# A change to a kernel

A Trainium2 kernel in raw Bass. Each change is traced through the code before it is run; then its result is given, and at the end why.

## The inputs

From the reference program:

~~~python
D_MODEL = 1024
BATCH = 1
SEQ = 256
DEPTH = 2
HEAD_DIM = 64
POOL_WIDTH = D_MODEL // 4
POOL_WINDOWS = (2, 4, 8, 16)
N_POOL_GROUPS = len(POOL_WINDOWS)
POOL_GC = POOL_WIDTH // N_POOL_GROUPS
ATTN_WIDTH = D_MODEL - POOL_WIDTH
N_ATTN_HEADS = ATTN_WIDTH // HEAD_DIM
DIL_PATTERNS = ((128, 1), (512, 4), (2048, 16))
HEADS_PER_PATTERN = N_ATTN_HEADS // len(DIL_PATTERNS)
ROT_DIM = HEAD_DIM // 4
ROPE_THETA = 500000.0
BLK = 128
D_FF = 4 * D_MODEL
PLE_DIM = 256
EPS = 1e-6
DEPTH_2 = 1
GRID_W = 64
CTX_LEN = 256
DN_HEADS = 4
DN_DK = 128
DN_DV = 128
DN_KEY = DN_HEADS * DN_DK
DN_VAL = DN_HEADS * DN_DV
DN_CONV = 3
CHUNK = 64
SC_WIDTH = 512
SC_CONV = 3
FN_GROUPS = 4
FN_GROUP_DIM = 128
FN_WIDTH = FN_GROUPS * FN_GROUP_DIM
N_BRANCH = 3
D_FF_2 = ((8 * D_MODEL // 3 + 255) // 256) * 256
IN_SIZES = (2 * DN_KEY + DN_VAL, DN_VAL, 4 * DN_HEADS, 3 * SC_WIDTH, FN_WIDTH)
N_IN = 2 * DN_KEY + DN_VAL + DN_VAL + 4 * DN_HEADS + 3 * SC_WIDTH + FN_WIDTH
def setup_inputs(seed=0):
    out = dict(first_inputs(seed))
    for name, value in second_inputs(seed + 1).items():
        if name != "x":
            out[name + "_2"] = value
    return out
def setup_inputs(seed=0):
    import zlib
    import numpy as np
    out = dict(_drawn_inputs(seed))
    spreads = {}
    factors = {'norm1': 4.89,
     'pool_scale': 5.317,
     'norm3': 200.0,
     'ctx_2': 34.408,
     'c_ctx_2': 52.512,
     'norm1_g_2': 6.743,
     'dn_onorm_g_2': 178.795,
     'b_gate_2': 8.0,
     'norm2_g_2': 64.0,
     'final_g_2': 28.112,
     'norm2': 7.203,
     'dn_a_log_2': 3.393,
     'dn_dt_bias_2': 3.375,
     'w_fn_out_2': 3.956}
    for name, (base, spread) in spreads.items():
        noise = np.random.default_rng([zlib.crc32(name.encode()), seed]).standard_normal(out[name].shape)
        drawn = base * np.exp(spread * noise) if base else spread * noise
        out[name] = jnp.asarray(drawn.astype(out[name].dtype))
    for name, factor in factors.items():
        out[name] = (out[name] * factor).astype(out[name].dtype)
    return out
~~~

## The kernel

This version passes the check below. Parts that the changes do not touch are left out, as marked.

~~~python
from contextlib import ExitStack
import numpy as np
import concourse.bass as bass
from concourse import mybir
F32 = mybir.dt.float32
F32R = mybir.dt.float32r
I32 = mybir.dt.int32
ALU = mybir.AluOpType
ACT = mybir.ActivationFunctionType
AX = mybir.AxisListType
P = 128
T = 256
# ... lines 13 to 15 left out
DEPTH = 2
HEAD = 64
# ... lines 18 to 20 left out
ROT = HEAD // 4
THETA = 500000.0
FF = 4096
FF2 = 2816
DN_H = 4
GRID_W = 64
# ... lines 27 to 32 stand in the diff
PI_A = 6.28125
PI_B = 0.0019350051879882812
PI_C = float(TWO_PI - PI_A - PI_B)
RAW = 4
PIECES = 4
CH = 2048
# ... lines 39 to 43 left out
SSQ2_AT = 3
LATE_MODS = 8
ROPE_MOVES = 16 * 4
def const_columns():
    at, out = 0, {}
    for name, width in (
# ... lines 50 to 56 stand in the diff
        at += width
    return out, at
def const_tables():
    cols, total = const_columns()
    a = np.zeros((P, total), np.float64)
    def put(name, v):
        s, w = cols[name]
        a[:, s:s + w] = v
    p = np.arange(P)[:, None]
    f = np.arange(P)[None, :]
    put("ident", p == f)
    put("ones", 1.0)
    half = ROT // 2
    inv = np.zeros((P, 1))
    for m in range(P):
        d = m % HEAD
        if d < ROT:
            inv[m, 0] = (-1.0 if d < half else 1.0) * np.float32(THETA) ** np.float32(-2.0 * (d % half) / ROT)
    put("inv_freq", inv)
# ... lines 76 to 78 left out
    mask = np.zeros((P, 3, 384))
    for g, (window, dil) in enumerate(GROUPS):
        for qt in range(TT):
            k = np.arange(P * (qt + 1))[None, :]
            dist = p + P * qt - k
            ok = (dist >= 0) & (dist % dil == 0) & (dist // dil <= window // dil)
            mask[:, g, P * qt:P * qt + k.size] = np.where(ok, 0.0, -BIG)
    put("mask", mask.reshape(P, -1))
    t = np.arange(T)
    cnt = np.zeros((P, 2, T))
    for i in range(2):
        for h in range(2):
            cnt[HEAD * h:HEAD * (h + 1), i] = 1.0 / np.minimum(t + 1, POOL_WINDOWS[2 * i + h])
    put("inv_cnt", cnt.reshape(P, -1))
    put("cum0", p <= f)
    put("cum1", p >= f)
    put("up0", np.where(f >= p, BIG, -BIG))
    put("up1", np.where(f <= p, BIG, -BIG))
# ... lines 97 to 106 stand in the diff
    ang = TWO_PI * ((p * f) % P) / P
    put("dft_ch", np.concatenate([np.cos(ang), np.sin(ang)], 1) / np.sqrt(P))
    return a.astype(np.float32)
LAYER_VECS = (("norm1", KT), ("norm2", KT), ("norm3", KT), ("pool_scale", 2))
LV = sum(n for _, n in LAYER_VECS)
TILE_A = (("final_norm", KT), ("norm1_g_2", KT), ("norm2_g_2", KT), ("final_g_2", KT),
# ... lines 113 to 115 left out
    out, at = {}, DEPTH * LV
# ... lines 117 to 138 left out
CTX_TOLD = dict(ba=1, ba2=1, sq=2, kn=2, rs=2, g=1, gcol=1, ecol_tok=2, bcol=1, tg=4,
                dl=0, el=4, A=4, P=2, T=2, XI=2, X=2 * LEVELS, Z=2 * (LEVELS - 1), N=2 * (LEVELS - 1), T2=2 * (LEVELS - 2),
                vb=4, kd=4, uw=4, vnew=2, state=4)
class Banks:
    def __init__(self, full, free):
        self.full, self.free = full, free
# ... lines 145 to 200 left out
    for at, entry in ((0, ("mod", 2 * j)), (1, ("mod", 2 * j + 1)), (1, ("modr", j)), (2, ("modc", j))):
# ... lines 202 to 212 left out
class Stream:
    def __init__(self):
        self.chunks, self.at, self.split, self.direct = [], {}, {}, {}
    def add(self, name, src, n=CH, direct=False):
        self.at[name] = len(self.chunks)
# ... lines 218 to 220 left out
    def slot(self, name):
# ... lines 222 to 226 left out
    def pieces(self, name, half=0):
# ... lines 228 to 232 left out
def two_blocks(nc, a, out):
    K, NK = const_columns()
    V, ROWS_A, NV = vec_columns()
    with ExitStack() as ctx:
# ... lines 237 to 239 left out
        def S(name):
            if name not in sems:
                sems[name] = ctx.enter_context(nc.semaphore(name))
            return sems[name]
# ... lines 244 to 270 left out
        ps = [ctx.enter_context(nc.psum_tensor(f"bank{b}", [P, 512], F32)) for b in range(8)]
# ... lines 272 to 287 left out
        def col(name, i=0, n=1):
            s = K[name][0] + i
            return kt[:, s:s + n]
        def vcol(name, i=0):
            return vec[:, V[name] + i:V[name] + i + 1]
        ident, ones = col("ident", 0, P), col("ones", 0, P)
        eps_col, lnq_col = col("eps"), col("ln_q")
        A = Arena()
# ... lines 296 to 302 left out
        g_A = A(4, 512)
        g_X = A(4, 512)
        g_T = A(4, 512)
# ... lines 306 to 392 left out
        def split_hi(act, name, halves=(0, 1)):
            n = st.width(name)
            for half in halves:
                slot = st.piece(name, half)
                if name == (0, 0) and half == 0:
                    act.wait_ge(S("first_half"), 16)
                elif name == (0, 0) or half == 0:
                    act.wait_ge(landed[st.slot(name)], st.loads(name))
# ... lines 401 to 403 left out
                nc.scalar.activation(whi[:, slot, 0:n], raw[:, st.slot(name), n * half:n * (half + 1)],
                                     ACT.Copy).then_inc(hi_ready, 1)
        def split_lo(dve, name, halves=(0, 1)):
            n = st.width(name)
            for half in halves:
                slot = st.piece(name, half)
                dve.wait_ge(hi_ready, st.pieces(name, half))
                nc.vector.tensor_tensor(wlo[:, slot, 0:n], raw[:, st.slot(name), n * half:n * (half + 1)],
                                        whi[:, slot, 0:n].bitcast(F32), ALU.subtract).then_inc(lo_ready, 1)
# ... lines 413 to 420 left out
        def project(pe, name, out_tile, kts, act_hi, act_lo, wait_act=None, first=True, last=True):
# ... lines 422 to 424 left out
            for half in range(2):
                slot = st.piece(name, half)
# ... lines 427 to 440 left out
        def project_wide(pe, name, two_banks, wait_act=None):
            for half in range(2):
                slot = st.piece(name, half)
# ... lines 444 to 459 left out
        def project_rows(pe, name, first_bank, hi, lo, first, last, half_way):
            for half in range(2):
                slot = st.piece(name, half)
# ... lines 463 to 481 left out
        def project_whole(pe, name, bank, act):
            pe.wait_ge(landed[st.slot(name)], st.loads(name))
# ... lines 484 to 489 left out
        def project_tokens(pe, name, bank):
            for half in range(2):
                slot = st.piece(name, half)
# ... lines 493 to 505 left out
        def all_heads(v):
            return v.unsqueeze(1).broadcast_to([P, DN_H, v.shape[1]])
        def h4(v):
            return v.rearrange("p (h n) -> p h n", h=DN_H)
        def pair(b):
            return ps[b][:, :].rearrange("p (m t) -> p m t", m=2)
        def chunk_of(g):
            return g // 2, g % 2
        class Delta:
            def __init__(self, small, sil, ktok, vtok, g_a, g_x, g_t, scr, g_kb, rs):
# ... lines 516 to 520 left out
                self.z_sm = small[:, 256:1280].rearrange("p (g n) -> p g n", g=2)
# ... lines 522 to 524 left out
                self.vb = flat[:, 2048:3072].rearrange("p (g n) -> p g n", g=2)
                self.kb = g_kb
                self.ktok, self.vtok, self.A, self.X, self.T, self.scr, self.rs = ktok, vtok, g_a, g_x, g_t, scr, rs
            def beta_of(self, g):
                d, n = chunk_of(g)
                return self.ba_beta[:, n, 4 * d:4 * d + 4]
# ... lines 531 to 548 stand in the diff
        def in_blocks(x, l):
            return x.rearrange("p (n s b) -> p n s b", s=2, b=1 << l)
# ... lines 551 to 557 stand in the diff
        ctx_tiles = [("k", 0), ("k", 1), ("v", 0), ("v", 1)]
        lat_tiles = [("q", 0), ("q", 1)] + ctx_tiles
        def conv_middle(x, b, tile):
            for m in range(2):
                ins = nc.scalar.activation(x[:, tile + m, :], ps[b][:, T * m:T * (m + 1)], ACT.Identity,
                                           scale=vcol("dn_conv_w_2", 12 + tile + m))
            return ins
        def conv_sides(dve, x, b, tile, row):
# ... lines 566 to 571 left out
            for m in range(2):
                y, z = view(x[:, tile + m, :]), view(ps[b][:, T * m:T * (m + 1)])
                ins = nc.vector.scalar_tensor_tensor(y[:, :, 0:row - 1], z[:, :, 1:row],
# ... lines 575 to 578 left out
        def ba_rows_sum(b, terms):
            for i, (k, x) in enumerate(terms):
                at, w = 32 * (i % 4), w_ba_row[:, 16 * k:16 * k + 32]
                mm = nc.tensor.matmul(ps[b][at:at + 32, 0:T], w, x, start=i < 4, stop=i >= len(terms) - 4,
                                      skip_group_check=True)
# ... lines 584 to 590 left out
        def act_ba_rows(act, part, rows):
            b = banks.wait_full(act, f"{part}_ba_rows")
            nc.scalar.activation(rows[:, 0:T], ps[b][:, 0:T], ACT.Copy).then_inc(banks.free[b], 1)
# ... lines 594 to 605 left out
        def pe_delta(pe, part, d_, take, fill):
            lat = part == "lat"
            told = lambda name, n: (S("dn_" + name), n + (CTX_TOLD[name] if lat else 0))
            C = lambda use: banks.claim(pe, f"{part}_{use}", take())
            F = banks.filled
            q_n, k_n, v_n, scr, z_sm = d_.q, d_.k, d_.v, d_.scr, d_.z_sm
            g_A, g_X, g_T = d_.A, d_.X, d_.T
            fill("ba")
            for i in range(4 if lat else 2):
                pe.wait_ge(*told("sq", i + 1))
                b = C(f"l2{i}")
                F(nc.tensor.matmul(ps[b][:, :], ones, scr[i % 2], start=True, stop=True), b)
            pe.wait_ge(*told("g", 1))
# ... lines 619 to 626 left out
            for n in range(TT):
                pe.wait_ge(*told("kn", 2))
# ... lines 629 to 639 left out
            def row_sums(g):
                d, n = chunk_of(g)
                pe.wait_ge(*told("tg", g + 1))
# ... lines 643 to 651 left out
            for i, g in enumerate(BY_CHUNK):
# ... lines 653 to 655 left out
                if d == 0:
                    b = C(f"kk{g}")
                    for hh in range(DN_H):
# ... lines 659 to 661 left out
                if lat and d == 0:
# ... lines 663 to 665 left out
                    for hh in range(DN_H):
                        mm = nc.tensor.matmul(ps[b][:, P * hh:P * (hh + 1)], k_n[:, hh, P * n:P * (n + 1)],
                                              q_n[:, hh, P * n:P * (n + 1)], start=True, stop=True)
                    F(mm, b)
                if not lat and i < 3:
                    row_sums(BY_CHUNK[i + 1])
                fill(f"T{i}")
            fill("P")
            for n in range(TT):
# ... lines 675 to 690 stand in the diff
                    pe.wait_ge(*told("Z", 2 * (lv - 1) + n + 1))
                    if lv > 1:
                        pe.wait_ge(*told("T2", 2 * (lv - 2) + n + 1))
                    else:
# ... lines 695 to 724 stand in the diff
            for step in range(2):
                for d in range(2):
                    g = group_of(d, step)
                    if lat or step == 1:
                        if step == 1:
                            pe.wait_ge(*told("state", d + 1))
                        elif lat:
                            pe.wait_ge(S("dn_state"), 4)
                        pe.wait_ge(*told("uw", 4))
                        b = C(f"ws{step}{d}")
                        for hh in range(DN_H):
                            mm = nc.tensor.matmul(ps[b][:, P * hh:P * (hh + 1)], h4(g_T[:, g, :])[:, hh, :],
                                                  state[:, d, hh, :], start=True, stop=True)
                        F(mm, b)
                for d in range(2):
                    g = group_of(d, step)
                    vnew = h4(g_A[:, g, :])
                    pe.wait_ge(*told("uw", 4))
                    if lat or step == 1:
                        ns += 1
                        pe.wait_ge(*told("vnew", ns))
# ... lines 746 to 756 left out
                    if step == 0 or not lat:
                        pe.wait_ge(*told("kd", 4))
# ... lines 759 to 780 left out
        def act_delta(act, part, d_, fill, settle=None):
            lat = part == "lat"
            told = lambda name, n: (S("dn_" + name), n + (CTX_TOLD[name] if lat else 0))
            W = lambda use: banks.wait_full(act, f"{part}_{use}")
            bank = lambda use: banks.bank(f"{part}_{use}")
            free = lambda ins, b: ins.then_inc(banks.free[b], 1)
            ktok, vtok, scr, rs = d_.ktok, d_.vtok, d_.scr, d_.rs
            g_A, g_X, g_T = d_.A, d_.X, d_.T
# ... lines 789 to 791 left out
            act.wait_ge(*told("ba", 1))
# ... lines 793 to 799 left out
            for i in range(4 if lat else 2):
                b = W(f"l2{i}")
                if i >= 1:
                    act.wait_ge(*(told("kn", i) if not lat else told("kn", i - 2) if i > 2 else (S("lat_qn"), i)))
# ... lines 804 to 812 left out
            act.wait_ge(*told("gcol", 1))
# ... lines 814 to 826 left out
            def decay(i):
# ... lines 828 to 832 left out
                for hh in range(DN_H):
                    ins = nc.scalar.activation(el[:, hh, :], ps[b][:, P * hh:P * (hh + 1)], ACT.Exp,
                                               bias=gcol[:, g, hh:hh + 1], scale=-1.0)
                free(ins, b)
# ... lines 837 to 839 left out
            for i, g in enumerate(BY_CHUNK):
                if lat:
                    b = W(f"grow{g}")
                    nc.scalar.activation(g_q[:, g, :], ps[b][:, :], ACT.Exp).then_inc(S("lat_egrow"), 1)
                    act.wait_ge(*told("dl", i + 1))
                    el = scr[1 + i % 2]
                    nc.scalar.activation(el, el, ACT.Exp, scale=-1.0).then_inc(S("dn_el"), 1)
                    act.wait_ge(S("lat_du"), i + 1)
                    nc.scalar.activation(g_dec[:, g, :], g_dec[:, g, :], ACT.Exp).then_inc(S("lat_eu"), 1)
                elif i < 3:
                    decay(i + 1)
# ... lines 851 to 857 stand in the diff
                for hh in range(DN_H):
                    ins = nc.scalar.activation(h4(to)[:, hh, :], of[:, hh, :], ACT.Copy, scale=cols[:, hh:hh + 1])
                return ins
            def keys_decayed(g):
                by_head(d_.kd[:, g, :], ktok[:, g % 2], kd_col[:, g, :]).then_inc(S("dn_kd"), 1)
            def values_rated(g):
                if g in (1, 2):
                    by_head(d_.kb[:, g % 2, :], ktok[:, g % 2], d_.bg_col[:, g, :])
                by_head(d_.vb[:, g % 2, :], vtok[:, g % 2], d_.beta_of(g))
                act.drain().then_inc(S("dn_vb"), 1)
            for lv in range(1, LEVELS):
                fill(f"z{lv}")
                if not lat and lv < 3:
                    keys_decayed(2 * lv - 2)
                    keys_decayed(2 * lv - 1)
# ... lines 873 to 881 stand in the diff
                fill(f"x{lv}")
                fill(f"t{lv}")
            for g in range(4):
                b = W(f"u{g}")
                free(nc.scalar.activation(g_A[:, g, :], ps[b][:, :], ACT.Copy), b)
                if lat or g in (1, 2):
                    b = W(f"w{g}")
                    free(nc.scalar.activation(g_T[:, g, :], ps[b][:, :], ACT.Copy), b)
# ... lines 890 to 904 left out
        def dve_delta(dve, part, d_, fill):
            lat = part == "lat"
            told = lambda name, n: (S("dn_" + name), n + (CTX_TOLD[name] if lat else 0))
            W = lambda use: banks.wait_full(dve, f"{part}_{use}")
            bank = lambda use: banks.bank(f"{part}_{use}")
            free = lambda ins, b: ins.then_inc(banks.free[b], 1)
            sil, scr, rs, z_sm = d_.sil, d_.scr, d_.rs, d_.z_sm
            g_A, g_X, g_T = d_.A, d_.X, d_.T
            ba_beta, ba_g, ba_t1, ba_t2 = d_.ba_beta, d_.ba_g, d_.ba_t1, d_.ba_t2
            gcol, gtot, kd_col, bg_col, eg_col, et_col = d_.gcol, d_.gtot, d_.kd_col, d_.bg_col, d_.eg_col, d_.et_col
            beta_of, x_new, t_new = d_.beta_of, d_.x_new, d_.t_new
# ... lines 916 to 939 left out
            dve.wait_ge(*told("ba2", 1))
# ... lines 941 to 949 left out
            for i in range(nq):
                v = sil[:, first + 2 * i:first + 2 * i + 2, :]
                dve.wait_ge(*told("rs", i + 1))
# ... lines 953 to 957 left out
            both = ps[b][:, 0:32].rearrange("p (s g c) -> p s g c", s=2, g=4)
# ... lines 959 to 963 left out
            dve.wait_ge(*told("ecol_tok", 1))
# ... lines 965 to 968 left out
            def key_products(i, g):
                d, n = chunk_of(g)
                b = W(f"kk{n}")
                dve.wait_ge(*told("el", i + 1))
                for hh in range(DN_H):
                    one = slice(P * hh, P * (hh + 1))
                    ins = nc.vector.scalar_tensor_tensor(g_A[:, g, one], ps[b][:, one], beta_of(g)[:, hh:hh + 1],
                                                         scr[1 + i % 2][:, one], ALU.mult, ALU.mult)
                if d == 1:
                    free(ins, b)
                dve.drain().then_inc(S("dn_A"), 1)
            def sibling_parts(n):
                if n == 0:
# ... lines 982 to 991 stand in the diff
                if not lat:
                    if i == 0:
                        key_products(0, g)
                    if i < 3:
                        key_products(i + 1, BY_CHUNK[i + 1])
# ... lines 997 to 1002 left out
                free(nc.vector.tensor_tensor(h4(scr[0]), h4(ps[b][:, :]), per_head(gcol[:, g, :]), ALU.subtract), b)
                dve.drain()
                nc.vector.tensor_tensor(h4(scr[1 + i % 2]), h4(scr[0]), all_heads(col(f"lo{d}", 0, P)), ALU.max).then_inc(
                    S("dn_dl"), 1)
                nc.vector.tensor_tensor(h4(g_dec[:, g, :]), h4(scr[0]), all_heads(col(f"up{d}", 0, P)),
# ... lines 1008 to 1011 left out
                ins = nc.vector.tensor_tensor(g_dec[:, g, :], ps[b][:, :], g_dec[:, g, :], ALU.mult)
                if d == 1:
                    free(ins, b)
                dve.drain().then_inc(S("lat_attn"), 1)
                fill(f"T{i}")
            fill("P")
# ... lines 1018 to 1041 stand in the diff
                    if lv < LEVELS - 1:
                        inverse_t(lv, n)
                    if lat:
                        inverse_x(lv, n)
                fill(f"x{lv}")
                for n in range(0 if lat else TT):
# ... lines 1048 to 1052 left out
            for step in range(2):
                for d in range(2):
                    g = group_of(d, step)
                    if lat or step == 1:
                        b = W(f"ws{step}{d}")
                        dve.wait_ge(*told("uw", 4))
                        free(nc.vector.tensor_tensor(g_A[:, g, :], g_A[:, g, :], ps[b][:, :], ALU.subtract), b)
                        dve.drain().then_inc(S("dn_vnew"), 1)
                for d in range(2):
# ... lines 1062 to 1071 left out
                    if step == 0 or not lat:
# ... lines 1073 to 1076 left out
                        else:
                            nc.vector.tensor_tensor(st, st, per_head(et_col[:, g, :]), ALU.mult)
                            dve.drain()
                            free(nc.vector.tensor_tensor(st, st, h4(ps[b][:, :]), ALU.add), b)
# ... lines 1081 to 1083 left out
        def pool_delta(pool, part, d_):
            lat = part == "lat"
            told = lambda name, n: (S("dn_" + name), n + (CTX_TOLD[name] if lat else 0))
            g_v = nc.gpsimd
            g_A, g_X, g_T = d_.A, d_.X, d_.T
            pool.wait_ge(*(told("g", 1) if lat else told("kn", 1)))
            for g in range(4):
                d, n = chunk_of(g)
                rates = per_head(d_.ba_g[:, n, 4 * d:4 * d + 4])
                if lat:
                    ins = g_v.tensor_tensor(h4(g_X[:, g, :]), all_heads(col(f"cum{d}", 0, P)), rates, ALU.mult)
                else:
# ... lines 1096 to 1110 stand in the diff
                return
            pool.wait_ge(*told("ecol_tok", 2))
            pool.wait_ge(S("lat_qn"), 2)
            for g in range(4):
                d, n = chunk_of(g)
                pool.wait_ge(S("lat_egrow"), BY_CHUNK.index(g) + 1)
                g_v.tensor_tensor(h4(g_q[:, g, :]), tok(d_.q, n), h4(g_q[:, g, :]), ALU.mult).then_inc(
# ... lines 1118 to 1120 left out
            for g in range(4):
                d, n = chunk_of(g)
                g_v.tensor_tensor(h4(d_.kd[:, g, :]), d_.ktok[:, n], per_head(d_.kd_col[:, g, :]), ALU.mult).then_inc(
                    S("dn_kd"), 1)
            pool.wait_ge(*told("bcol", 1))
            for g in range(4):
                d, n = chunk_of(g)
                if g >= 2:
                    pool.wait_ge(*told("uw", g - 1))
# ... lines 1130 to 1178 left out
        A = Arena()
# ... lines 1180 to 1183 left out
        A = Arena(after_tables)
# ... lines 1185 to 1204 left out
        def _(pe):
# ... lines 1206 to 1213 left out
            def mod_chunk(i, take):
# ... lines 1215 to 1221 left out
                pe.wait_ge(landed[st.slot(name)], st.loads(name))
                for k in range(4):
                    mm = nc.tensor.matmul(ps[b][32 * k:32 * (k + 1), :], mod_cond[:, 4 * r + k, :],
                                          raw[:, st.slot(name), 512 * k:512 * (k + 1)], start=r == 0, stop=r == 1,
                                          skip_group_check=True)
# ... lines 1227 to 1249 left out
            for layer in range(DEPTH):
# ... lines 1251 to 1308 left out
                for kind, x in ATT[layer]:
# ... lines 1310 to 1317 left out
                    elif kind == "V":
# ... lines 1319 to 1322 left out
                        for i in range(2):
# ... lines 1324 to 1327 left out
                            nc.tensor.matmul(o[:, 0:T], vh[:, 0, :], pt[:, 0:T], start=True, stop=False,
                                             skip_group_check=True)
                            mm = nc.tensor.matmul(o[:, P:T], vh[:, 1, :], pt[:, T:T + P], start=False, stop=True,
                                                  skip_group_check=True)
# ... lines 1332 to 1433 left out
            for g in range(4):
# ... lines 1435 to 1437 left out
                nc.tensor.matmul(ps[b][:, P:T], fn_o[g // 2][:, g % 2, :], ch_sin, start=True, stop=False,
                                 skip_group_check=True)
            for g in range(4):
                b = banks.bank(f"fch{g}")
                full(nc.tensor.matmul(ps[b][0:1, P:T], fn_u[g // 2][:, g % 2, P:P + 1], ch_cos, start=False, stop=True,
                                      skip_group_check=True), b)
# ... lines 1444 to 1513 left out
        def _(act):
            full = lambda use: banks.wait_full(act, use)
            free = lambda ins, b: ins.then_inc(banks.free[b], 1)
            def mod_copy(j):
                act.wait_ge(direct_done, st.direct["mod", 2 * j + 1] + 1)
                nc.scalar.activation(rows_of(j), ps[banks.bank(f"mod{j}")][:, :], ACT.Copy).then_inc(S("mod_copied"), 1)
# ... lines 1520 to 1551 left out
            for layer in range(DEPTH):
# ... lines 1553 to 1588 left out
                nc.scalar.activation(phi[:, :, :], pair(b), ACT.Copy).then_inc(S("p_hi"), 1)
# ... lines 1590 to 1616 left out
                if layer == CTX_LAYER:
                    for c in range(2):
# ... lines 1619 to 1622 left out
                        for m in range(2):
                            k = 2 * c + m
                            ins = nc.scalar.activation(hc[:, k, :], ps[b][:, T * m:T * (m + 1)], ACT.Identity,
# ... lines 1626 to 1628 left out
                def values(c):
                    done(7 + c)
                    b = bank(f"v{c}")
                    for t in range(TT):
                        ins = nc.scalar.activation(v_t[:, t, 256 * c:256 * (c + 1)], ps[b][:, T * t:T * (t + 1)],
# ... lines 1634 to 1664 left out
                for kind, x in ATT[layer]:
# ... lines 1666 to 1672 left out
                    elif kind == "V":
                        b = W(f"pv{x}")
                        nc.scalar.activation(xhi[:, 2 + x, :], ps[b][:, 0:T], ACT.Copy).then_inc(S("cat_hi"), 1)
                    elif kind == "pool":
                        b = W("pool")
                        for i in range(2):
                            at = layer * LV + 24 + i
                            ins = nc.scalar.activation(xhi[:, i, :], ps[b][:, T * i:T * (i + 1)], ACT.Copy,
                                                       scale=vec[:, at:at + 1])
                        ins.then_inc(S("cat_hi"), 1)
# ... lines 1683 to 1697 left out
                def step():
# ... lines 1699 to 1712 left out
                    if kind == "up":
# ... lines 1714 to 1719 left out
                        nc.scalar.activation(yhi[:, 2 * (j % 2):2 * (j % 2) + 2, :], relu2[j % 2],
                                             ACT.Copy).then_inc(S("relu_hi"), 1)
# ... lines 1722 to 1774 left out
            rms(W("norm1"), T, 1.0 / D, rstd[:, :], bias=col("eps2")).then_inc(S("post_rstd"), 1)
# ... lines 1776 to 1834 left out
            for c in range(2):
                b = W(f"fpos{c}")
                nc.scalar.activation(yhi[:, 2 * c:2 * c + 2, :], pair(b), ACT.Copy).then_inc(S("branch_hi"), 1)
            for n, br in enumerate((2, 1, 0)):
                for c in range(4):
                    nxt(l + 1)
                    act.wait_ge(S("gate_sum"), 4 * n + c + 1)
                    for m in range(2):
                        k = 2 * c + m
                        ins = nc.scalar.activation(gate[:, k, :], gate[:, k, :], ACT.Sigmoid,
                                                   bias=vcol("b_gate_2", KT * br + k))
                    ins.then_inc(S("gate_sig"), 1)
                    if n == 2 and c == 3:
                        ln_exp_tables()
                    if n and c == 0:
                        src = (sc_y, o_n)[n - 1]
                        act.wait_ge(S("sc_done") if n == 1 else S("o_done"), 1)
                        for i in range(2):
                            nc.scalar.activation(yhi[:, 2 * i:2 * i + 2, :], src[:, 2 * i:2 * i + 2, :],
                                                 ACT.Copy).then_inc(S("branch_hi"), 1)
# ... lines 1855 to 1858 left out
            for k in range(KT):
                act.wait_ge(S("y_merged"), 8 + k // 2 + 1)
                nc.scalar.activation(xhi[:, k, :], merged[:, k, :], ACT.Copy).then_inc(S("merged_hi"), 1)
# ... lines 1862 to 1873 left out
            for j in range(FF2 // 256):
# ... lines 1875 to 1882 left out
                nc.scalar.activation(yhi[:, 2 * (j % 2):2 * (j % 2) + 2, :], ff_p[j % 2], ACT.Copy).then_inc(
# ... lines 1884 to 1906 left out
        def _(dve):
            v = nc.vector
            full = lambda use: banks.wait_full(dve, use)
            free = lambda ins, b: ins.then_inc(banks.free[b], 1)
            def squares(src, dst, out, name):
                v.tensor_tensor(dst, src, src, ALU.mult)
                dve.drain()
                v.tensor_reduce(out, dst.rearrange("p k t -> p t k"), AX.X, ALU.add).then_inc(S(name), 1)
            def modulated(src, gain, shift, name, act_name, before=0):
                for k in range(KT + 2):
# ... lines 1917 to 1919 left out
                    if k >= 2:
                        dve.wait_ge(S(name[1]), before + k - 1)
                        v.scalar_tensor_tensor(xlo[:, k - 2, :], mt[:, k - 2, :], shift(k - 2),
                                               xhi[:, k - 2, :].bitcast(F32), ALU.add,
                                               ALU.subtract).then_inc(S(act_name), 1)
# ... lines 1925 to 1975 left out
            for k in range(KT):
# ... lines 1977 to 1979 left out
                v.scalar_tensor_tensor(in_lo[k], ps[b][:, T * (k % 2):T * (k % 2 + 1)], vec[:, k:k + 1],
                                       in_hi[k].bitcast(F32), ALU.mult, ALU.subtract).then_inc(S("n1_act"), 1)
# ... lines 1982 to 1984 left out
            for layer in range(DEPTH):
# ... lines 1986 to 1990 left out
                def norm_lo(name, at, tiles=range(KT), hi=all_hi, lo=all_lo, before=0):
                    for k in tiles:
                        wait(name + "_hi", before + k + 1, KT)
                        v.scalar_tensor_tensor(lo[k], h[:, k, :], gain(at + k),
                                               hi[k].bitcast(F32), ALU.mult, ALU.subtract).then_inc(
# ... lines 1996 to 2020 left out
                def maxima(first, last):
                    for n in range(first, last):
# ... lines 2023 to 2027 left out
                        ins = v.tensor_tensor_reduce(prob[:, hd, P:384], ps[b][:, P:384], mask[:, P:384], 1.0, -3e38,
# ... lines 2029 to 2047 left out
                def weights(batch):
# ... lines 2049 to 2062 left out
                    for hd in heads(batch):
                        g, i = hd // HPG, hd % 2
                        for t in range(TT):
                            e = prob[:, hd, P * t:P * t + P * (t + 1)]
                            ins = v.tensor_scalar(e, e, fac[:, g, batch, i, t:t + 1], None, ALU.mult)
                        ins.then_inc(S("prob_ready"), 1)
# ... lines 2069 to 2095 left out
                if layer == CTX_LAYER:
                    for c in range(2, 4):
                        b = W(f"ctx{c}")
                        for m in range(2):
                            j = 2 * c + m
                            ins = v.tensor_scalar(hc[:, j, :], ps[b][:, T * m:T * (m + 1)], gains[:, 1, j:j + 1],
# ... lines 2102 to 2120 left out
                for kind, x in ATT[layer]:
# ... lines 2122 to 2134 left out
                    else:
                        b = bank("pool")
                        for i in range(2):
                            ins = v.scalar_tensor_tensor(xlo[:, i, :], ps[b][:, T * i:T * (i + 1)], gain(24 + i),
# ... lines 2139 to 2145 left out
                def step():
# ... lines 2147 to 2163 left out
                    if kind == "up":
# ... lines 2165 to 2177 left out
                        v.tensor_tensor(ylo[:, y2, :], relu2[j % 2], yhi[:, y2, :].bitcast(F32), ALU.subtract).then_inc(
# ... lines 2179 to 2310 left out
            def merged_lo(c):
                for k in (2 * c, 2 * c + 1):
                    dve.wait_ge(S("merged_hi"), k + 1)
                    v.tensor_tensor(xlo[:, k, :], merged[:, k, :], xhi[:, k, :].bitcast(F32), ALU.subtract).then_inc(
                        S("merged_act"), 1)
            for n in range(3):
                for c in range(4):
# ... lines 2318 to 2324 left out
                    if n and c == 0:
                        src = (sc_y, o_n)[n - 1]
                        for i in range(2):
                            dve.wait_ge(S("branch_hi"), 2 * n + i + 1)
                            s2 = slice(2 * i, 2 * i + 2)
                            v.tensor_tensor(ylo[:, s2, :], src[:, s2, :], yhi[:, s2, :].bitcast(F32),
                                            ALU.subtract).then_inc(S("branch_act"), 1)
# ... lines 2332 to 2510 left out
    rows = [np.asarray(inputs[n])[l] for l in range(DEPTH) for n, _ in LAYER_VECS]
# ... lines 2512 to 2522 left out
~~~

## The check

Each version is built for the chip and then run in the instruction-level simulator with its race detector on. The run must end, and the outputs must be finite and agree with the reference within bounds. A version can fail by a data race, a semaphore race, a deadlock, NaN or inf, wrong values, a read of memory that it has not written, or a refusal by the build. The simulator fills memory that was never written with NaN and refuses most reads of bytes that still belong to an earlier tile.

## Change 1, to the kernel above

~~~diff
--- before.py
+++ after.py
@@ -27,6 +27,8 @@
 EPS = 1e-6
 BIG = 1e30
 LEVELS = 7
+H = P // 2
+HALVES = (slice(0, H), slice(H, P))
 QSCALE = HEAD ** -0.5
 TWO_PI = 2.0 * np.pi
 MAGIC = 1.5 * 2.0 ** 23
@@ -50,7 +52,7 @@
         ("ident", P), ("ones", P), ("eps", 1), ("ln_q", 1), ("eps2", 1), ("even", 1), ("inv_freq", 1), ("pad", 1),
         ("mask", 3 * 384), ("inv_cnt", 2 * T),
         ("cum0", P), ("cum1", P), ("up0", P), ("up1", P), ("lo0", P), ("lo1", P), ("big", P),
-        ("sib", P * LEVELS),
+        ("sib", H * (LEVELS - 1)), ("idc", H),
         ("dft_cos", T), ("dft_nsin", T), ("dft_ch", 2 * P),
     ):
         out[name] = (at, width)
@@ -97,10 +99,12 @@
     put("lo0", np.where(f < p, -BIG, BIG))
     put("lo1", np.where(f > p, -BIG, BIG))
     put("big", np.where(f == p, BIG, 0.0))
-    sib = np.zeros((P, LEVELS, P))
-    for l in range(LEVELS):
-        sib[:, l] = (p >> (l + 1) == f >> (l + 1)) & (p >> l != f >> l)
+    sib = np.zeros((P, LEVELS - 1, H))
+    pc, fc = p % H, f[:, 0:H]
+    for l in range(LEVELS - 1):
+        sib[:, l] = (pc >> (l + 1) == fc >> (l + 1)) & (pc >> l != fc >> l)
     put("sib", sib.reshape(P, -1))
+    put("idc", pc == fc)
     ang = TWO_PI * ((p * t[None, :]) % T) / T
     put("dft_cos", np.cos(ang) / np.sqrt(T))
     put("dft_nsin", np.where(p == 0, (-1.0) ** t[None, :], -np.sin(ang)) / np.sqrt(T))
@@ -531,18 +535,24 @@
             def x_slot(self, g):
                 d, n = chunk_of(g)
                 return self.X[:, 2 * (1 - d) + n, :]
+            def x_mixed(self, slot):
+                return self.X[:, slot, 256:512]
             def x_new(self, n, l):
-                return woven(self.X[:, n, :], 1024, l)
-            def x_new_of(self, n, hh, l):
-                return woven(h4(self.X[:, n, :])[:, hh, :], 1024, l, P)
+                return woven(own(self.X[:, n, :]), 1024, l, 256)
+            def x_new_of(self, n, hh, l, rows):
+                return woven(of_head(self.X[:, n, :], hh)[rows, :], 1024, l, H)
             def t_new(self, n, l):
-                return woven(self.T[:, n, :], 1024, l)
-            def t_new_of(self, n, hh, l):
-                return woven(h4(self.T[:, n, :])[:, hh, :], 1024, l, P)
+                return woven(own(self.T[:, n, :]), 1024, l, 256)
+            def t_new_of(self, n, hh, l, rows):
+                return woven(of_head(self.T[:, n, :], hh)[rows, :], 1024, l, H)
             def rest(self, x, n):
-                return bass.AP(x.tensor, x[:, 2 + n, :].offset, [x[:, 0, :].ap[0], [2, 256], [1 - 1024, 2]])
+                return bass.AP(x.tensor, x[:, 2 + n, :].offset, [x[:, 0, :].ap[0], [H, DN_H], [2, H // 2], [1 - 1024, 2]])
             def other(self, x, n):
-                return bass.AP(x.tensor, x[:, n, :].offset, [x[:, n, :].ap[0], [P, DN_H], [2, 64], [1025, 2]])
+                return bass.AP(x.tensor, x[:, n, :].offset, [x[:, n, :].ap[0], [H, DN_H], [2, H // 2], [1025, 2]])
+        def own(x):
+            return x[:, 0:256]
+        def of_head(x, hh):
+            return x[:, H * hh:H * (hh + 1)]
         def woven(first, step, l, n=512):
             return bass.AP(first.tensor, first.offset,
                            [first.ap[0], [2 << l, n >> (l + 1)], [step + (1 << l), 2], [1, 1 << l]])
@@ -551,7 +561,11 @@
         def in_pairs(x):
             return x.rearrange("p (n s) -> p n s", s=2)
         def per_pair(m):
-            return m.rearrange("p (n s) -> p n s", s=2).unsqueeze(1).broadcast_to([P, DN_H, 64, 2])
+            return m.rearrange("p (n s) -> p n s", s=2).unsqueeze(1).broadcast_to([P, DN_H, H // 2, 2])
+        def pairs_of(x):
+            return own(x).rearrange("p (h n s) -> p h n s", h=DN_H, s=2)
+        def own_heads(x):
+            return own(x).rearrange("p (h n) -> p h n", h=DN_H)
         def tok(x, n):
             return x[:, :, P * n:P * (n + 1)]
         conv_names = {"q": 0, "k": 4, "v": 8}
@@ -675,16 +689,22 @@
                 pe.wait_ge(*told("P", n + 1))
                 b = C(f"x0{n}")
                 for hh in range(DN_H):
-                    mm = nc.tensor.transpose(ps[b][:, P * hh:P * (hh + 1)], h4(g_A[:, 2 + n, :])[:, hh, :], ident)
+                    for rows in HALVES:
+                        mm = nc.tensor.matmul(of_head(ps[b], hh)[rows, :], of_head(g_A[:, 2 + n, :], hh)[rows, :],
+                                              ident[rows, rows], start=True, stop=True)
                 F(mm, b)
             fill("x0")
             for lv in range(1, LEVELS):
                 for n in range(TT):
                     pe.wait_ge(*told("X", 2 * (lv - 1) + n + 1))
                     b = C(f"z{lv}{n}")
+                    across = lv == LEVELS - 1
                     for hh in range(DN_H):
-                        mm = nc.tensor.matmul(ps[b][:, P * hh:P * (hh + 1)], h4(g_A[:, n, :])[:, hh, :],
-                                              d_.x_new_of(n, hh, lv), start=True, stop=True)
+                        for half in range(2):
+                            rows, to = HALVES[half], HALVES[1 - half if across else half]
+                            x = of_head(g_X[:, n + 2 * half, :], hh)[rows, :] if across else d_.x_new_of(n, hh, lv, rows)
+                            mm = nc.tensor.matmul(of_head(ps[b], hh)[to, :], h4(g_A[:, n, :])[rows, hh, to], x,
+                                                  start=True, stop=True)
                     F(mm, b)
                 fill(f"z{lv}")
                 for n in range(TT):
@@ -695,30 +715,45 @@
                         pe.wait_ge(*told("T", n + 1))
                     b = C(f"xz{lv}{n}")
                     for hh in range(DN_H):
-                        mm = nc.tensor.matmul(ps[b][:, P * hh:P * (hh + 1)], h4(z_sm[:, n, :])[:, hh, :],
-                                              d_.t_new_of(n, hh, lv), start=True, stop=True)
+                        for half in range(2):
+                            rows, to = HALVES[half], HALVES[1 - half if across else half]
+                            t = of_head(g_T[:, n + 2 * half, :], hh)[rows, :] if across else d_.t_new_of(n, hh, lv, rows)
+                            mm = nc.tensor.matmul(of_head(ps[b], hh)[to, :], of_head(z_sm[:, n, :], hh)[rows, :], t,
+                                                  start=True, stop=True)
                     F(mm, b)
                 fill(f"x{lv}")
                 for n in range(TT):
                     pe.wait_ge(*told("N", 2 * (lv - 1) + n + 1))
                     b = C(f"t{lv}{n}")
                     for hh in range(DN_H):
-                        mm = nc.tensor.transpose(ps[b][:, P * hh:P * (hh + 1)], h4(g_A[:, 2 + n, :])[:, hh, :], ident)
+                        for half in range(2):
+                            rows, to = HALVES[half], HALVES[1 - half if across else half]
+                            mm = nc.tensor.matmul(of_head(ps[b], hh)[to, :], of_head(g_A[:, 2 + n, :], hh)[rows, :],
+                                                  ident[rows, rows], start=True, stop=True)
                     F(mm, b)
                 fill(f"t{lv}")
             for g in range(4):
                 pe.wait_ge(*told("X", 2 * LEVELS))
                 pe.wait_ge(*told("vb", g + 1))
+                d, n = chunk_of(g)
+                mixed, alone = HALVES[1 - d], HALVES[d]
+                vb, kb, x = h4(d_.vb[:, g % 2, :]), h4(d_.kb[:, g % 2, :]), d_.x_slot(g)
+                both = d_.x_mixed(2 * (1 - d) + n)
                 b = C(f"u{g}")
                 for hh in range(DN_H):
-                    mm = nc.tensor.matmul(ps[b][:, P * hh:P * (hh + 1)], h4(d_.x_slot(g))[:, hh, :],
-                                          h4(d_.vb[:, g % 2, :])[:, hh, :], start=True, stop=True)
+                    nc.tensor.matmul(ps[b][mixed, P * hh:P * (hh + 1)], of_head(both, hh), vb[:, hh, :], start=True, stop=True)
+                for hh in range(DN_H):
+                    mm = nc.tensor.matmul(ps[b][alone, P * hh:P * (hh + 1)], of_head(x, hh)[alone, :], vb[alone, hh, :],
+                                          start=True, stop=True)
                 F(mm, b)
                 if lat or g in (1, 2):
                     b = C(f"w{g}")
+                    w = h4(ps[b])
                     for hh in range(DN_H):
-                        mm = nc.tensor.matmul(ps[b][:, P * hh:P * (hh + 1)], h4(d_.kb[:, g % 2, :])[:, hh, :],
-                                              h4(d_.x_slot(g))[:, hh, :], start=True, stop=True)
+                        nc.tensor.matmul(w[:, hh, mixed], kb[:, hh, :], of_head(both, hh), start=True, stop=True)
+                    for hh in range(DN_H):
+                        mm = nc.tensor.matmul(w[:, hh, alone], kb[alone, hh, :], of_head(x, hh)[alone, :],
+                                              start=True, stop=True)
                     F(mm, b)
                 fill(f"u{g}")
             ns = 0
@@ -851,7 +886,7 @@
                 fill(f"T{i}")
             fill("P")
             for n in range(TT):
-                nc.scalar.activation(d_.rest(g_X, n), per_pair(ident), ACT.Copy).then_inc(S("dn_XI"), 1)
+                nc.scalar.activation(d_.rest(g_X, n), per_pair(col("idc", 0, H)), ACT.Copy).then_inc(S("dn_XI"), 1)
             fill("end")
             fill("x0")
             def by_head(to, of, cols):
@@ -873,9 +908,14 @@
                 if not lat and 3 <= lv < 5:
                     act.wait_ge(*told("bcol", 1))
                     values_rated(lv - 3)
+                if lv == LEVELS - 1:
+                    act.wait_ge(*told("X", 2 * (LEVELS - 1)))
+                    for slot in range(4):
+                        rows = HALVES[slot // 2]
+                        nc.scalar.activation(d_.x_mixed(slot)[rows, :], own(g_X[:, slot, :])[rows, :], ACT.Copy)
                 for n in range(TT):
                     b = W(f"xz{lv}{n}")
-                    ins = nc.scalar.activation(g_A[:, 2 + n, :], ps[b][:, :], ACT.Copy)
+                    ins = nc.scalar.activation(own(g_A[:, 2 + n, :]), own(ps[b]), ACT.Copy)
                     if lv == LEVELS - 1:
                         free(ins, b)
                     act.drain().then_inc(S("dn_N"), 1)
@@ -982,10 +1022,11 @@
                     dve.wait_ge(S("ctx_rest"), 1)
                 nc.vector.tensor_tensor(g_A[:, n, :], g_A[:, n, :], g_A[:, 2 + n, :], ALU.add)
                 dve.drain()
-                nc.vector.tensor_tensor(h4(g_A[:, 2 + n, :]), h4(g_A[:, n, :]), all_heads(col("sib", 0, P)), ALU.mult)
+                for rows in HALVES:
+                    nc.vector.tensor_tensor(own_heads(g_A[:, 2 + n, :])[rows], h4(g_A[:, n, :])[rows, :, rows],
+                                            all_heads(col("sib", 0, H))[rows], ALU.mult)
                 dve.drain().then_inc(S("dn_P"), 1)
-                nc.vector.tensor_tensor(d_.other(g_T, n), per_pair(ident),
-                                        g_A[:, 2 + n, :].rearrange("p (h n s) -> p h n s", h=DN_H, s=2), ALU.subtract)
+                nc.vector.tensor_tensor(d_.other(g_T, n), per_pair(col("idc", 0, H)), pairs_of(g_A[:, 2 + n, :]), ALU.subtract)
                 dve.drain().then_inc(S("dn_T"), 1)
             for i, g in enumerate(BY_CHUNK):
                 d, n = chunk_of(g)
@@ -1018,24 +1059,33 @@
             for n in range(TT):
                 b = W(f"x0{n}")
                 dve.wait_ge(*told("XI", n + 1))
-                free(nc.vector.tensor_tensor(d_.other(g_X, n), per_pair(ident), ps[b][:, :].rearrange("p (h n s) -> p h n s", h=DN_H, s=2),
+                free(nc.vector.tensor_tensor(d_.other(g_X, n), per_pair(col("idc", 0, H)), pairs_of(ps[b]),
                                              ALU.subtract), b)
                 dve.drain().then_inc(S("dn_X"), 1)
             fill("x0")
             def inverse_t(lv, n):
                 b = bank(f"xz{lv}{n}")
                 dve.wait_ge(*told("N", 2 * (lv - 1) + n + 1))
-                free(nc.vector.tensor_tensor(t_new(n, lv), t_new(n, lv), in_blocks(ps[b][:, :], lv), ALU.subtract), b)
+                free(nc.vector.tensor_tensor(t_new(n, lv), t_new(n, lv), in_blocks(own(ps[b]), lv), ALU.subtract), b)
                 dve.drain().then_inc(S("dn_T2"), 1)
             def inverse_x(lv, n):
                 b = W(f"t{lv}{n}")
-                free(nc.vector.tensor_tensor(x_new(n, lv), x_new(n, lv), in_blocks(ps[b][:, :], lv), ALU.subtract), b)
+                if lv == LEVELS - 1:
+                    for slot, rows in ((n, HALVES[1]), (2 + n, HALVES[0])):
+                        ins = nc.vector.tensor_scalar(d_.x_mixed(slot)[rows, :], own(ps[b])[rows, :], -1.0, None, ALU.mult)
+                else:
+                    ins = nc.vector.tensor_tensor(x_new(n, lv), x_new(n, lv), in_blocks(own(ps[b]), lv), ALU.subtract)
+                free(ins, b)
                 dve.drain().then_inc(S("dn_X"), 1)
             for lv in range(1, LEVELS):
                 for n in range(TT):
                     b = W(f"z{lv}{n}")
-                    free(nc.vector.tensor_tensor(h4(z_sm[:, n, :]), h4(ps[b][:, :]), all_heads(col("sib", P * lv, P)),
-                                                 ALU.mult), b)
+                    if lv == LEVELS - 1:
+                        ins = nc.vector.tensor_copy(own(z_sm[:, n, :]), own(ps[b]))
+                    else:
+                        ins = nc.vector.tensor_tensor(own_heads(z_sm[:, n, :]), own_heads(ps[b]),
+                                                      all_heads(col("sib", H * lv, H)), ALU.mult)
+                    free(ins, b)
                     dve.drain().then_inc(S("dn_Z"), 1)
                 fill(f"z{lv}")
                 for n in range(TT):
@@ -1096,15 +1146,16 @@
                     ins = g_v.tensor_tensor(h4(g_X[:, g, :]), all_heads(col("big", 0, P)), rates, ALU.add)
                 ins.then_inc(S("dn_tg"), 1)
             for n in range(TT):
-                g_v.tensor_copy(d_.rest(g_T, n), per_pair(ident))
+                g_v.tensor_copy(d_.rest(g_T, n), per_pair(col("idc", 0, H)))
             for n in range(TT if lat else 0):
                 pool.wait_ge(*told("A", 2 * n + 2))
                 g_v.tensor_tensor(g_A[:, n, :], g_A[:, n, :], g_A[:, 2 + n, :], ALU.add)
                 pool.drain()
-                g_v.tensor_tensor(h4(g_A[:, 2 + n, :]), h4(g_A[:, n, :]), all_heads(col("sib", 0, P)), ALU.mult)
+                for rows in HALVES:
+                    g_v.tensor_tensor(own_heads(g_A[:, 2 + n, :])[rows], h4(g_A[:, n, :])[rows, :, rows],
+                                      all_heads(col("sib", 0, H))[rows], ALU.mult)
                 pool.drain().then_inc(S("dn_P"), 1)
-                g_v.tensor_tensor(d_.other(g_T, n), per_pair(ident),
-                                  g_A[:, 2 + n, :].rearrange("p (h n s) -> p h n s", h=DN_H, s=2), ALU.subtract)
+                g_v.tensor_tensor(d_.other(g_T, n), per_pair(col("idc", 0, H)), pairs_of(g_A[:, 2 + n, :]), ALU.subtract)
                 pool.drain().then_inc(S("dn_T"), 1)
             if not lat:
                 pool.drain().then_inc(S("ctx_rest"), 1)
~~~

### Trace

1. Hunks in order.
   - Constants: `H = 64`, `HALVES`. Table `sib` goes from 896 to 64·6 = 384 columns, and `idc` adds 64.
   - `const_tables`: `sib` is refilled in half-local coordinates, and `idc` is `pc == fc`.
   - `Delta`: `x_mixed` is columns 256:512 of an X slot. `x_new`, `t_new`, `rest` and `other` shrink to 256 columns. `own`, `of_head`, `pairs_of` and `own_heads` are new.
   - PE: x0, z, xz and t become 64×64 matmuls on partition halves, and u and w split into mixed and alone parts.
   - ACT: `rest(g_X)` takes `idc`, level 6 gains a wait on `dn_X` with four copies into `x_mixed`, and N copies 256 columns.
   - DVE: the P, T, X, T2 and Z steps shrink, and level 6 gets its own branches.
   - Pool: T and P shrink likewise.

2. Do the tables cover every index? `sib` holds levels 0..5. The reads are `col("sib", 0, H)` and `col("sib", H * lv, H)` in the `else` of `lv == LEVELS - 1`, so lv = 1..5, ending at 64·5+64 = 384. `put("sib", ...)` gets (128, 384) and `put("idc", ...)` gets (128, 64). The table shrinks by 448 columns. The load of `kt` is in lines left out; `idc` lies directly after `sib`, and ACT, which read `ident` before, now reads `idc`. The printed lines show no split load.

3. Are all elements of X and T written? `other` for slot n: s=0 gives slot n, column 64h+2m; s=1 adds 1025, giving slot n+2, column 64h+2m+1, with m = 0..31. `rest` starts at slot 2+n: s=0 gives slot n+2 even columns, and s=1 adds 1−1024, giving slot n odd columns. Together they fill columns 0:256 of both slots on all 128 partitions. Shapes are [P,4,32,2] on both sides: `per_pair(col("idc",0,H))` and `pairs_of`. Nothing in the own half stays unwritten.

4. Woven views: level 1 with n=64 gives [4,16],[1026,2],[1,2], and 16·2·2 = 64. Level 5 gives [64,1],[1056,2],[1,32] = 64. The full form at level 5 is [64,4],[1056,2],[1,32] = 256, matching `in_blocks(own(ps[b]), 5)` as 4·2·32. Level 6 never uses a woven view, which would have had zero blocks: PE picks `of_head` under `across`, DVE skips `inverse_t` by `lv < LEVELS - 1`, and `inverse_x` branches.

5. Does the level 6 algebra hold? The old z kept only sibling blocks: z[64:128, 0:64] = A[0:64, 64:128]ᵀ·X_n[0:64]. New half 0: `rows`=0:64, `to`=64:128, lhsT `h4(g_A[:, n, :])[rows, hh, to]`, x from slot n. These are equal, so the unmasked `tensor_copy` is right.
   For xz, half 1 has z at partitions 64:128, T from slot n+2 rows 64:128, and output at 0:64, which is the old block [0:64, 64:128].
   For t, half 0 transposes that onto 64:128. DVE then writes `x_mixed(n)[HALVES[1]]` as −ps. The old target there was zero before the subtraction, so the value agrees. Slot 2+n with `HALVES[0]` is the mirror.

6. Is `x_mixed` complete at u? ACT writes slots 0,1 rows 0:64 and slots 2,3 rows 64:128. DVE writes slots 0,1 rows 64:128 and slots 2,3 rows 0:64. All 128 rows are covered. For d=1 the slot is n and lower triangular: columns 0:64 need all rows (`mixed = HALVES[0]`), and columns 64:128 need rows 64:128 (`alone = HALVES[1]`). For d=0 the slot is 2+n with the halves exchanged. u puts mixed and alone on output partitions and w puts them in columns; each covers all 512 columns on 128 partitions, so ACT's full-bank reads find written PSUM.

7. Is ACT's unsignalled copy ordered before PE's read? After the copies ACT issues N and `act.drain().then_inc(S("dn_N"), 1)`. PE waits for `dn_N` at 2·5+n+1 = 11 and 12 before t6, hence before u. The drain covers the earlier copies, as the Trainium skill's PSUM page says a drain waits for the engine to go idle. The copies' input is gated by `told("X", 12)`: x0 gives 2 and levels 1..5 give 10, which makes 12. Level 6 DVE writes only columns 256:512, so the read of own columns meets no writer, and the two engines' `x_mixed` rows are disjoint. This closes.

8. Could that wait hang? PE itself requires X 11 and 12 before z6, and DVE produces X 12 at level 5 in both lat and ctx paths, before it needs anything of ACT's level 6. ACT's level 5 N precedes it. No cycle.

9. Old users of columns 256:512 of X: Pool's rate products, which PE reads in `row_sums`. XI overwrites the same slots at columns 0:256 well before level 6. X at 12 follows XI, and PE is past `row_sums` by its program order before x0. The later lat reuse had to wait for ctx u and w reads of all X already.

10. Do the half matmuls collide in a bank? In x0 and levels 1..6, row tile 0 and row tile 64 alternate into one bank. The Trainium skill's PSUM page measures the collision for different row tiles in one bank × quadrant, while quoting a stricter vendor sentence per bank. Halves always go to different 64-partition outputs (`to`), so the quadrants are disjoint. In w the alone matmul writes every quadrant from rows 64:128 after K=128 matmuls; those span all row groups, so the pair is not two disjoint row tiles, and the alone ones share one row tile. Every matmul has `start=True, stop=True`, so cleared bits cost no sums.

11. Operand legality: lhsT and rhs start on the same partitions (0 or 64), output starts at 0 or 64, and `ident[rows, rows]` is a 64 identity. In the P step, input, mask and output share the start partition, so no VectorE quadrant mismatch arises. The P drain follows both halves. `inverse_x` frees its bank on the second of two in-order VectorE instructions. Pool touches only SBUF.

12. `w = h4(ps[b])` calls `rearrange` on the tensor without a slice, where other printed lines write `ps[b][:, :]`. The programming model shows `tensor.rearrange(...)` in its own form, so the printed evidence does not make this a refusal; it stays a residual risk.

13. The riskiest new access is the mixed slot, written by two engines and read by PE; the `dn_N` drain and X at 14 close it. Row-tile sharing of a bank and the unsliced `h4(ps[b])` remain as smaller doubts. No certain fault was met, so the forecast is a pass.

Verdict before the run: it passes the check (chance of passing: 78 in 100).

### Result

The version passed the check. It also gave the right result on a Trainium2 chip.

## Why change 1 passed

A near version failed with a data race:

~~~text
PsumBankConflict: PSUM bank conflict (core 0): PE WRITE(bank4) and the earlier PE WRITE(bank4) both use PSUM bank 4, partitions 64-95, and nothing orders them: the earlier instruction is PE instruction #4106 and engine PE is only synchronized with PE instructions through #4051. PSUM collision: two Tensor Engine matmuls from different row tiles (stationary operands at SBUF partitions 64 and 0, tiling mode 64x64) write the same PSUM bank quadrant (partitions 64-127 and 64-127) without ordering. The PE array runs different row tiles of one tiling mode concurrently; on trn2 this is NRT error 1004 (PSUM_COLLISION) at 4 or more fp32 columns per matmul and silently wrong sums at 1-2 columns.
[cut]
~~~

From that version to this one:

~~~diff
--- before.py
+++ after.py
@@ -536,6 +536,6 @@
                 d, n = chunk_of(g)
                 return self.X[:, 2 * (1 - d) + n, :]
-            def x_off(self, n):
-                return self.X[:, n, 256:512]
+            def x_mixed(self, slot):
+                return self.X[:, slot, 256:512]
             def x_new(self, n, l):
                 return woven(own(self.X[:, n, :]), 1024, l, 256)
@@ -737,29 +737,22 @@
                 pe.wait_ge(*told("vb", g + 1))
                 d, n = chunk_of(g)
-                mixed = 1 - d
-                below, into = HALVES[1 - mixed], HALVES[mixed]
-                vb, kb, x, off = h4(d_.vb[:, g % 2, :]), h4(d_.kb[:, g % 2, :]), d_.x_slot(g), d_.x_off(n)
+                mixed, alone = HALVES[1 - d], HALVES[d]
+                vb, kb, x = h4(d_.vb[:, g % 2, :]), h4(d_.kb[:, g % 2, :]), d_.x_slot(g)
+                both = d_.x_mixed(2 * (1 - d) + n)
                 b = C(f"u{g}")
                 for hh in range(DN_H):
-                    for half in (mixed, 1 - mixed):
-                        rows = HALVES[half]
-                        mm = nc.tensor.matmul(ps[b][rows, P * hh:P * (hh + 1)], of_head(x, hh)[rows, :], vb[rows, hh, :],
-                                              start=True, stop=half != mixed, skip_group_check=True)
+                    nc.tensor.matmul(ps[b][mixed, P * hh:P * (hh + 1)], of_head(both, hh), vb[:, hh, :], start=True, stop=True)
                 for hh in range(DN_H):
-                    mm = nc.tensor.matmul(ps[b][into, P * hh:P * (hh + 1)], of_head(off, hh)[below, :], vb[below, hh, :],
-                                          start=False, stop=True, skip_group_check=True)
+                    mm = nc.tensor.matmul(ps[b][alone, P * hh:P * (hh + 1)], of_head(x, hh)[alone, :], vb[alone, hh, :],
+                                          start=True, stop=True)
                 F(mm, b)
                 if lat or g in (1, 2):
                     b = C(f"w{g}")
+                    w = h4(ps[b])
                     for hh in range(DN_H):
-                        for half in (mixed, 1 - mixed):
-                            rows = HALVES[half]
-                            at = P * hh + H * half
-                            mm = nc.tensor.matmul(ps[b][:, at:at + H], kb[rows, hh, :], of_head(x, hh)[rows, :],
-                                                  start=True, stop=half != mixed, skip_group_check=True)
+                        nc.tensor.matmul(w[:, hh, mixed], kb[:, hh, :], of_head(both, hh), start=True, stop=True)
                     for hh in range(DN_H):
-                        at = P * hh + H * mixed
-                        mm = nc.tensor.matmul(ps[b][:, at:at + H], kb[below, hh, :], of_head(off, hh)[below, :],
-                                              start=False, stop=True, skip_group_check=True)
+                        mm = nc.tensor.matmul(w[:, hh, alone], kb[alone, hh, :], of_head(x, hh)[alone, :],
+                                              start=True, stop=True)
                     F(mm, b)
                 fill(f"u{g}")
@@ -916,4 +909,9 @@
                     act.wait_ge(*told("bcol", 1))
                     values_rated(lv - 3)
+                if lv == LEVELS - 1:
+                    act.wait_ge(*told("X", 2 * (LEVELS - 1)))
+                    for slot in range(4):
+                        rows = HALVES[slot // 2]
+                        nc.scalar.activation(d_.x_mixed(slot)[rows, :], own(g_X[:, slot, :])[rows, :], ACT.Copy)
                 for n in range(TT):
                     b = W(f"xz{lv}{n}")
@@ -1074,5 +1072,6 @@
                 b = W(f"t{lv}{n}")
                 if lv == LEVELS - 1:
-                    ins = nc.vector.tensor_scalar(d_.x_off(n), own(ps[b]), -1.0, None, ALU.mult)
+                    for slot, rows in ((n, HALVES[1]), (2 + n, HALVES[0])):
+                        ins = nc.vector.tensor_scalar(d_.x_mixed(slot)[rows, :], own(ps[b])[rows, :], -1.0, None, ALU.mult)
                 else:
                     ins = nc.vector.tensor_tensor(x_new(n, lv), x_new(n, lv), in_blocks(own(ps[b]), lv), ALU.subtract)
~~~

The change could most easily have broken where u and w add the off-diagonal block to a diagonal half. The near version made that sum in PSUM. For d=0, `mixed` is 1, so `of_head(x, hh)[rows, :]` at partitions 64:128 writes output partitions 64-127. Then `of_head(off, hh)[below, :]`, at partitions 0:64, writes the same outputs with `start=False`. These are two row tiles of 64x64 mode in one bank quadrant, as the message names. The likely pair is in a u bank with d=0, since w's stationary `kb[rows, hh, :]` is 128 columns wide.

This version gathers both halves in SBUF. ACT copies the diagonal half into `x_mixed` and DVE writes the negated block beside it. One K=128 matmul, `of_head(both, hh)`, then does the sum. In u, `mixed` and `alone` outputs lie in different quadrants. In w, the alone matmuls of one g share a single row tile, and the mixed ones use all rows. At every inverse level, the two halves write opposite `to` partitions.

The deciding rule, that row tiles of one mode must not write one bank × quadrant unordered, is in the message and the Trainium skill's PSUM page. PE sees complete operands through `dn_N` at 11 and 12 and `dn_X` at 14.

The trace in hindsight. Step 10 decided it, with steps 6 and 7 showing that the operand behind the K=128 matmul is complete. One phrase there is false: "the alone matmul writes every quadrant from rows 64:128". With `alone = HALVES[d]`, that holds for d=1; for g = 0 and 1 it is rows 0:64. The conclusion survives, because the four alone matmuls of one g share a row tile either way. In step 4, "zero blocks" at level 6 holds only for the per-head views (64 >> 7); the 256-column views that DVE would have used give 256 >> 7 = 2 blocks, and no level 6 code uses either. Step 9 rested on left-out lines for the lat reuse of X and for where lat calls `row_sums`. Step 2 left the load of `kt` unseen. The pass settles step 12's doubt: the build takes `h4(ps[b])`. The chip result also supports the opposite-quadrant writes of step 10.

To carry over. When matmuls are split into 64-row halves, list for each PSUM bank the stationary start partition and the output quadrants, and check that no two row tiles of one tiling mode write the same quadrant unordered, above all where one half accumulates onto the other.
